# A change to a kernel

A Trainium2 kernel in raw Bass. Each change is traced through the code before it is run; then its result is given, and at the end why.

## The inputs

From the reference program:

~~~python
D_MODEL = 2048
BATCH = 1
SEQ = 256
DEPTH = 2
N_A = DEPTH // 2
N_B = DEPTH - N_A
DA_HEADS = 8
DA_HEAD_DIM = 128
DA_ROT = DA_HEAD_DIM // 4
DA_QKV = 3 * DA_HEADS * 2 * DA_HEAD_DIM
MLA_HEADS = 16
Q_LORA = 384
KV_LORA = 512
QK_NOPE = 128
QK_ROPE = 64
V_DIM = 128
D_FF = 4 * D_MODEL
ROPE_THETA = 500000.0
Q_BLOCK = 128
NORM_EPS = 1e-6
SUBLN_EPS = 1e-5
kernel_name = "yoco_diffattn_mla_hybrid"
_drawn_inputs = setup_inputs
def setup_inputs(seed: int = 0) -> dict:
    key = jax.random.key(seed)
    ks = jax.random.split(key, 24)
    f32 = jnp.float32
    def w(k, shape, fan_in):
        return jax.random.normal(k, shape, f32) * (fan_in ** -0.5)
    def gain(k, shape):
        return 1.0 + 0.02 * jax.random.normal(k, shape, f32)
    return {
        "x": jax.random.normal(ks[0], (BATCH, SEQ, D_MODEL), f32),
        "positions": jnp.broadcast_to(jnp.arange(SEQ, dtype=jnp.int32), (BATCH, SEQ)),
        "a_norm_g": gain(ks[1], (N_A, D_MODEL)),
        "a_w_qkv": w(ks[2], (N_A, D_MODEL, DA_QKV), D_MODEL),
        "a_lambda": 0.1 * jax.random.normal(ks[3], (N_A, 4, DA_HEAD_DIM), f32),
        "a_subln_g": gain(ks[4], (N_A, 2 * DA_HEAD_DIM)),
        "a_w_o": w(ks[5], (N_A, DA_HEADS * 2 * DA_HEAD_DIM, D_MODEL), DA_HEADS * 2 * DA_HEAD_DIM),
        "kv_in_norm_g": gain(ks[6], (D_MODEL,)),
        "w_dkv": w(ks[7], (D_MODEL, KV_LORA + QK_ROPE), D_MODEL),
        "kv_norm_g": gain(ks[8], (KV_LORA,)),
        "w_ukv": w(ks[9], (KV_LORA, MLA_HEADS * (QK_NOPE + V_DIM)), KV_LORA),
        "b_norm_g": gain(ks[10], (N_B, D_MODEL)),
        "b_w_dq": w(ks[11], (N_B, D_MODEL, Q_LORA), D_MODEL),
        "b_q_norm_g": gain(ks[12], (N_B, Q_LORA)),
        "b_w_uq": w(ks[13], (N_B, Q_LORA, MLA_HEADS * (QK_NOPE + QK_ROPE)), Q_LORA),
        "b_w_o": w(ks[14], (N_B, MLA_HEADS * V_DIM, D_MODEL), MLA_HEADS * V_DIM),
        "mlp_norm_g": gain(ks[15], (DEPTH, D_MODEL)),
        "w_up": w(ks[16], (DEPTH, D_MODEL, D_FF), D_MODEL),
        "w_down": w(ks[17], (DEPTH, D_FF, D_MODEL), D_FF),
        "final_norm_g": gain(ks[18], (D_MODEL,)),
    }
def setup_inputs(seed=0):
    import zlib
    import numpy as np
    out = dict(_drawn_inputs(seed))
    spreads = {}
    factors = {'a_subln_g': 4.101,
     'kv_in_norm_g': 8.0,
     'kv_norm_g': 8.0,
     'b_norm_g': 8.0,
     'b_q_norm_g': 8.0,
     'mlp_norm_g': 2.714,
     'final_norm_g': 2.868}
    for name, (base, spread) in spreads.items():
        noise = np.random.default_rng([zlib.crc32(name.encode()), seed]).standard_normal(out[name].shape)
        drawn = base * np.exp(spread * noise) if base else spread * noise
        out[name] = __import__('jax').numpy.asarray(drawn.astype(out[name].dtype))
    for name, factor in factors.items():
        out[name] = (out[name] * factor).astype(out[name].dtype)
    return out
~~~

## The kernel

This version passes the check below. Parts that the changes do not touch are left out, as marked.

~~~python
from contextlib import ExitStack
import concourse.bass as bass
import numpy as np
from concourse import mybir
F32 = mybir.dt.float32
F32R = mybir.dt.float32r
I32 = mybir.dt.int32
ALU = mybir.AluOpType
ACT = mybir.ActivationFunctionType
AX = mybir.AxisListType
P = 128
SEQ, D = 256, 2048
TT = SEQ // P
KC = D // P
NB = 512
DFF = 4 * D
DA_HEADS, DA_DIM, DA_ROT = 8, 128, 32
# ... lines 18 to 26 left out
QUARTERS = DFF // D
# ... lines 28 to 33 left out
B_MLP = [B_WO + JB, 0]
B_DKV = B_MLP[0] + 2 * JB * QUARTERS
# ... lines 36 to 39 left out
B_END = B_MLP[1] + 2 * JB * QUARTERS
U_UP, U_QUARTER = JB // 2, JB
U_WO = (2 * DA_PAIRS, DA_PAIRS)
U_MLP = [(U_WO[0] + 2, U_WO[1] + 2), None]
U_DKV = (U_MLP[0][0] + U_QUARTER * QUARTERS, U_MLP[0][1] + U_QUARTER * QUARTERS)
# ... lines 45 to 53 left out
DOWN_FIRST = ((0, 0), (0, 1), (1, 0), (1, 1))
DOWN_LAST = ((0, 3), (1, 3))
SUMS = {"T1": 1, "T3": 2, "T2": 3, "T4": 4}
def groups_of(l):
    made = [("up", l, 0, 1)]
    for q in range(QUARTERS - 1):
        made += [("first", l, q), ("down", l, q, 0), ("down", l, q, 1), ("up", l, q + 1, 0), ("up", l, q + 1, 1)]
    return made + [("first", l, QUARTERS - 1)]
# ... lines 62 to 68 stand in the diff
V_INIT, V_WO, V_MLP0, V_BWO, V_MLP1 = 0, 4, 8, 12, 16
TWO_PI = 2 * np.pi
def twelve_bit_parts(value, n):
    parts = []
    for _ in range(n):
        e = np.floor(np.log2(abs(value))) - 11
        part = np.trunc(value / 2.0 ** e) * 2.0 ** e
        parts.append(float(part))
# ... lines 77 to 90 left out
def trunk(nc, x, positions, a_w_qkv, a_lambda, a_w_o, w_dkv, w_ukv, b_w_dq, b_w_uq, b_w_o, w_up, w_down,
# ... lines 92 to 100 left out
    with ExitStack() as ctx:
# ... lines 102 to 105 left out
        def sem(name):
            return ctx.enter_context(nc.semaphore(name))
        xs = sb("xs", [P, TT, D])
# ... lines 109 to 118 left out
        xT = xs[:].rearrange("p t (c n) -> p (t c) n", c=KC // TT)
# ... lines 120 to 130 left out
        o_sb = sb("o_sb", [P, 2, TT, 2 * DA_DIM])
        up_sq = o_sb[:].rearrange("p a t n -> p (a t n)").rearrange("p (t n) -> p t n", t=TT)
        v_mla = o_sb[:].rearrange("p a t n -> p (a t n)").rearrange("p (t n) -> p t n", t=TT)
        junk = sb("junk", [P, 2, NB])
# ... lines 135 to 148 left out
        rs = sb("rs", [P, 5, TT])
# ... lines 150 to 190 left out
        down_shared = [half for both in (junk, o_sb) for half in (
# ... lines 192 to 195 left out
        lam_rows = o_sb[:, 0].rearrange("p t (a n) -> p (t a) n", a=2)
# ... lines 197 to 231 left out
        drained = [sem(f"drained{s}") for s in range(2)]
# ... lines 233 to 279 left out
        act_rebuilt = sem("act_rebuilt")
        form_step = sem("form_step")
        form_hi = sem("form_hi")
        form_lo = sem("form_lo")
        w_summed = sem("w_summed")
        extra_hi_ready = sem("extra_hi_ready")
        extra_lo_ready = sem("extra_lo_ready")
        pe_extra = sem("pe_extra")
        shared_copied = sem("shared_copied")
# ... lines 289 to 295 stand in the diff
        lat_rs = sem("lat_rs")
        ckv_ready = sem("ckv_ready")
        latT_done = sem("latT_done")
        latT_hi = sem("latT_hi")
        latT_lo = sem("latT_lo")
        krT_ready = sem("krT_ready")
        xg_ready = sem("xg_ready")
        y2_ready = sem("y2_ready")
        out_ready = [sem("out_ready0"), sem("out_ready1")]
        block = ctx.enter_context(nc.Block())
        @block.sync
        def _(sp):
# ... lines 308 to 346 left out
            for j in range(JB):
                sp.dma_start(xs[:, :, NB * j:NB * j + NB], x_tok[:, :, NB * j:NB * j + NB]).then_inc(x_in, 16)
# ... lines 349 to 352 left out
            def mlp(l):
                def up(q, j):
# ... lines 355 to 357 left out
                def move_quads(q, j):
                    n = JB * (QUARTERS * l + q) + j
# ... lines 360 to 366 left out
                def first_down(q):
                    b = B_MLP[l] + 2 * JB * q + JB
                    for k, (j, r) in enumerate(DOWN_FIRST + ((0, 2), (1, 2)) + DOWN_LAST):
# ... lines 370 to 373 left out
                def pair(q):
                    b = B_MLP[l] + 2 * JB * q + JB + 2
                    order = ((2, 0), (2, 1), (2, 2), (3, 2), (3, 0), (2, 3), (3, 3), (3, 1))
                    for i, (j, r) in enumerate(order):
                        src = W_DOWN[l][:, KC * q + 4 * r:KC * q + 4 * r + 4, NB * j:NB * j + NB]
                        quad(b + i // 4, i % 4, src, later=int(i in (0, 6)))
                def up_pair(q, i, after_pair=False):
                    b = B_MLP[l] + 2 * JB * q + 2 * i
                    order = ((0, 1), (0, 2), (0, 3), (0, 0), (1, 0), (1, 1), (1, 2), (1, 3))
                    for k, (j, r) in enumerate(order):
# ... lines 384 to 388 left out
                with sp.Fori(0, 2) as j:
                    up(0, j)
                up_pair(0, 1)
                for q in range(QUARTERS - 1):
# ... lines 393 to 396 left out
                q = QUARTERS - 1
# ... lines 398 to 425 left out
            for t in range(TT):
                for j in range(3 - t):
                    sp.wait_ge(out_ready[t], j + 1)
                    col = NB * (j if j < 2 else 3)
                    y = y_last[:, t, :] if j == 2 else xs[:, t, col:col + NB]
# ... lines 431 to 433 left out
        def _(pool):
# ... lines 435 to 445 left out
            def stream_scale(t):
                pool.wait_ge(xstat, 2 * t + 2)
                nc.gpsimd.tensor_tensor(rs[:, t, :], xms2[:, t, :], neg_half[:, 0:TT], ALU.pow).then_inc(rs_ready, 1)
# ... lines 449 to 451 left out
            def shared_sums_added(l, key, c0):
                nth = DOWN_SHARE[key]
                q = key[2]
                for s in range(2):
                    pool.wait_ge(drained[s], 2 * (U_MLP[l][s] + U_QUARTER * q + U_UP + c0 // 2 + 1))
                pool.wait_ge(shared_scaled, 2 * nth + 2)
                for t, both in enumerate((junk[:].rearrange("p a n -> p (a n)"), o_sb[:].rearrange("p a t n -> p (a t n)"))):
                    pool.dma_start(xs[:, t, NB * c0:NB * c0 + 2 * NB], both, accum_op=ALU.add).then_inc(shared_added, 16)
            def mlp_shared(l):
# ... lines 461 to 466 stand in the diff
            mlp_shared(0)
            stream_scale(2)
            for k in range(2):
                pool.wait_ge(lat_ms, k + 1)
                nc.gpsimd.tensor_tensor(lrs[:, k, :], lms[:, k, :], neg_half[:, 0:TT], ALU.pow).then_inc(lat_rs, 1)
            mlp_shared(1)
            for t in range(TT):
                pool.wait_ge(xstat, 11 + 2 * t)
                nc.gpsimd.tensor_tensor(rs[:, 4, t:t + 1], xms2[:, 4, t:t + 1], neg_half[:, 0:1], ALU.pow).then_inc(rs_ready, 1)
        @block.tensor
        def _(pe):
            mm, tr = nc.tensor.matmul, nc.tensor.transpose
            def wait_bank(s, uses, bank):
                if not (isinstance(uses, int) and uses == 0):
                    pe.wait_ge(drained[s], 2 * uses - 1 + bank)
# ... lines 482 to 536 left out
            def keep_busy(n):
                for _ in range(n):
                    mm(side[2][:, 0:P], junk[:, 0, 0:P], junk[:, 0, 0:P], start=True, stop=True)
# ... lines 540 to 589 left out
            def da_values(p, v_drained):
                pe.wait_ge(drained[0], v_drained)
# ... lines 592 to 763 left out
            def transpose_cq():
                pe.wait_ge(drained[0], 2 * (U_DKV[0] + 1))
# ... lines 766 to 798 left out
            def mla_scores(g, pr):
                pe.wait_ge(drained[1], 2 * (U_MLA[1] + 2 * g) + 2)
                pe.wait_ge(drained[0], 2 * (U_MLA[0] + 2 * g) + 2)
# ... lines 802 to 823 left out
            def mla_values(g, pr):
                pe.wait_ge(drained[0], 2 * (U_MLA[0] + 2 * g + 1) + 2)
# ... lines 826 to 883 left out
        def _(act):
# ... lines 885 to 920 left out
            def x_squares(v, s, uses):
                j = v % JB
                for t in range(TT):
                    act.wait_ge(drained[s], 2 * uses + t - 1)
# ... lines 925 to 927 left out
            def x_move(v):
                act.wait_ge(x_turns, v - JB + 1)
                act.wait_ge(xT_lo, 4 * v)
                for a in range(4):
                    act.dma_start(quads_moved[:, :, a, :], quads[32 * a:32 * a + 32, :]).then_inc(x_moves, 16)
            def x_hi(v, gain):
                act.wait_ge(x_moves, 64 * (v - JB) + 64)
                c = JB * (v % JB)
                high = opA[:, c:c + 4, 0, :].rearrange("p f (a n) -> p f a n", n=32)
                if gain is None:
                    fn(high, sqT, ACT.Copy).then_inc(xT_hi, 4)
                    return
                for k in range(4):
                    fn(high[:, k], sqT[:, k], ACT.Copy,
                       scale=gains[:, gain + c + k:gain + c + k + 1]).then_inc(xT_hi, 1)
# ... lines 943 to 982 left out
            def drain_scaled(b, s, dst, scale, n=NB):
                act.wait_ge(bank0_done, b + 1)
                for t in range(TT):
                    if t:
                        used(b)
                    fn(dst(t), acc[s][:, t, 0:n], ACT.Copy, scale=scale(t)).then_inc(drained[s], 1)
            def drain_qkv(b, s, dst, i=None):
# ... lines 990 to 992 left out
                drain_scaled(b, s, lambda t: dst[:, t, :], lambda t: rs[:, 0, t:t + 1])
            def drain_v(b, t):
# ... lines 995 to 998 left out
                fn(v_hl[:, 0, t, :], acc[0][:, t, :], ACT.Copy, scale=rs[:, 0, t:t + 1]).then_inc(v_hi, 1)
            def both(b0, n=2):
                return sides[:, b0:b0 + n, :].rearrange("p b (h t) -> p (b h) t", h=2)
            def copy_q(p, turned):
                act.wait_ge(qkT_done, 2 * p + 1)
                fn(q_first[:], turned[:, :, 0:P], ACT.Copy)
                fn(q_hi, turned[:, :, P:SEQ], ACT.Copy).then_inc(qkT_ready, 1)
            def copy_k(p):
                act.wait_ge(qkT_done, 2 * p + 2)
                fn(k_first[:], both(2)[:, :, 0:P], ACT.Copy)
                fn(k_hi, both(2), ACT.Copy).then_inc(qkT_ready, 1)
# ... lines 1010 to 1016 left out
            def copy_attnT(p, turned):
                for h in range(2):
                    act.wait_ge(attnT_done, 2 * p + h + 1)
                    fn(attnT_hl[:, 0, h, :], turned[h][:, 0:KEYS], ACT.Copy).then_inc(attnT_ready, 1)
# ... lines 1021 to 1039 left out
            def qkv(p, first, last=False):
# ... lines 1041 to 1074 left out
                if first:
                    split(b + 2, 2)
                    asides = {3: copy_q_drain_k}
                else:
                    drain_qkv(b + 1, 1, stage, 2 * p + 1)
                    split(b + 2, 2)
                    asides = {}
# ... lines 1082 to 1091 left out
                asides.update({6: copy_k_and_o, 9: drain_v_and_exps})
# ... lines 1093 to 1113 left out
            def mlp(l, v_in, v_out, nxt, squares_from):
                u = U_MLP[l]
                def hid_high(q, j):
                    act.wait_ge(sq_moves, 64 * (JB * (QUARTERS * l + q) + j) + 64)
                    fn(opB[:, 4 * j:4 * j + 4, 0, :].rearrange("p f (a n) -> p f a n", n=32), sqT,
                       ACT.Copy).then_inc(hid_hi, 1)
                def drain_up(j):
                    s = 1 - j
                    used(B_MLP[l] + j)
                    fn(squares, turn_order(acc[s][:].rearrange("p t n -> p (t n)")), ACT.Relu).then_inc(drained[s], 2)
                    act.wait_ge(drained[s], 2 * u[s] + 2)
# ... lines 1125 to 1129 left out
                def square_first(q, i):
                    act.wait_ge(drained[1], 2 * (u[1] + U_QUARTER * q + i) + 2)
                    fn(squares, turn_order(up_sq.rearrange("p t n -> p (t n)")), ACT.Relu).then_inc(relu_done, 2)
                    act.wait_ge(relu_done, 4 * UP_PAIR["up", l, q, i] + 2)
                    square()
                def square_second(q, i):
                    for t in range(TT):
                        act.wait_ge(drained[0], 2 * (u[0] + U_QUARTER * q + i) + t + 1)
                        fn(squares[:, 4 * t:4 * t + 4], turn_order(up_shared[2 * t + 1]), ACT.Relu).then_inc(relu_done, 1)
                    act.wait_ge(relu_done, 4 * UP_PAIR["up", l, q, i] + 4)
# ... lines 1140 to 1145 left out
                def copy_shared():
                    for k in range(4):
                        fn(down_shared[k], side[k], ACT.Copy).then_inc(shared_copied, 1)
                def scale_shared(key):
                    act.wait_ge(shared_sums, 4 * SHARE[key] + 4)
                    act.wait_ge(rs_ready, 2 * l + 2)
                    for t, both in enumerate((junk[:].rearrange("p a n -> p (a n)"), o_sb[:].rearrange("p a t n -> p (a t n)"))):
                        fn(both, both, ACT.Copy, scale=rs[:, 2 * l + 1, t:t + 1]).then_inc(shared_scaled, 1)
# ... lines 1154 to 1176 left out
                def first_down(q):
# ... lines 1178 to 1187 left out
                    for hf in range(4, 8):
                        split(b + 1, hf)
                        if hf == 5 and q < QUARTERS - 1:
# ... lines 1191 to 1194 left out
                def pair(q):
# ... lines 1196 to 1200 left out
                    scale_shared(("first", l, q))
# ... lines 1202 to 1206 left out
                    act.wait_ge(shared_added, 32 * DOWN_SHARE["first", l, q] + 32)
                    copy_shared()
                    split(b + 2, 2)
                def up_pair(q, i, after):
                    b = B_MLP[l] + 2 * JB * q + 2 * i
                    split(b, 3)
                    if after == "up":
                        square_second(q, i - 1)
                    split(b, 4)
                    if after == "up":
# ... lines 1217 to 1219 left out
                    if after == "down":
                        between = {"B22": lambda: scale_shared(("down", l, q - 1, 0))}
                    seven(GROUP["up", l, q, i], b, 6, (3, b), (0, b + 1), between)
# ... lines 1223 to 1225 left out
                    if after == "down":
                        act.wait_ge(shared_added, 32 * DOWN_SHARE["down", l, q - 1, 0] + 32)
# ... lines 1228 to 1235 left out
                def last_gains():
                    act.wait_ge(hid_lo, 2 * JB * 2 * QUARTERS)
                    act.dma_start(g_high, final_norm_g[D // 2:D].partition_broadcast(P)).then_inc(g_high_in, 16)
                body(B_MLP[l], {4: lambda: x_move(v_in + JB - 1), 7: lambda: x_hi(v_in + JB - 1, G_MLP[l])})
                drain_up(0)
                body(B_MLP[l] + 1, {3: lambda: form_high(x_forms[0], FORM_SETS * l), 6: lambda: hid_high(0, 0)})
                drain_up(1)
                up_pair(0, 1, "plain")
                for q in range(QUARTERS - 1):
                    first_down(q)
                    pair(q)
                    up_pair(q + 1, 0, "down")
                    up_pair(q + 1, 1, "up")
# ... lines 1249 to 1270 stand in the diff
                    else:
                        body(b, asides, nxt=nxt if j == JB - 1 else None)
                        x_squares(squares_from + j, s, u[s] + U_QUARTER * q + U_UP + j // 2 + 1)
            def last_squares(t):
                if t == 0:
                    act.wait_ge(x_last, 1)
                    fn(junk[:, 0, :], xs[:, 0, D - NB:D], ACT.Square, accum_out=xss[:, 4, 0, JB - 1:JB]).then_inc(xsq, 1)
                    return
                for k in range(2):
                    act.wait_ge(x_last, k + 3)
                    fn(junk[:, 1, last_cols[k]], xs[:, 1, D - NB + SEQ * k:D - NB + SEQ * (k + 1)], ACT.Square,
                       accum_out=xss_part[:, k:k + 1]).then_inc(xsq, 1)
            mlp(0, V_WO, V_MLP0, "dkv", V_MLP0)
            def latent(k, b, s, dst, n, c0):
                act.wait_ge(rs_ready, 3)
                used(b)
                for t in range(TT):
                    fn(dst[:, t, 0:n], acc[s][:, t, 0:n], ACT.Copy, scale=rs[:, 2, t:t + 1]).then_inc(drained[s], 1)
                for t in range(TT):
                    act.wait_ge(drained[s], 2 * U_DKV[s] + t + 1)
                    if k:
                        act.wait_ge(lat_ss, t + 1)
                    fn(junk[:, t, 0:n - c0], dst[:, t, c0:n], ACT.Square,
# ... lines 1294 to 1304 left out
            body(B_DKV, {4: lambda: x_move(V_MLP0 + JB - 1), 7: lambda: x_hi(V_MLP0 + JB - 1, None)}, kind="dkv", nxt="rq")
# ... lines 1306 to 1324 left out
            def mla_v(g):
                act.wait_ge(pe_halves, 8 * (B_MLA + g) + 8)
                fn(v_mla, acc[0][:], ACT.Copy).then_inc(drained[0], 2)
# ... lines 1328 to 1333 left out
            def mla_exps(g, pr):
                act.wait_ge(q_scaled, 2)
                for m in (2 * pr, 2 * pr + 1):
                    act.wait_ge(bias_ready, 4 * DA_PAIRS + 4 * g + m + 1)
                    for t, (c0, c1) in enumerate(((0, P), (P, KEYS))):
# ... lines 1339 to 1391 left out
            for t in range(TT):
# ... lines 1393 to 1395 left out
                fn(y, y, ACT.Copy, scale=rs[:, 4, t:t + 1]).then_inc(y2_ready, 1)
# ... lines 1397 to 1403 left out
        def _(dve):
            tt_, ts_, stt = nc.vector.tensor_tensor, nc.vector.tensor_scalar, nc.vector.scalar_tensor_tensor
# ... lines 1406 to 1441 left out
            def x_turn(v, s, added):
                dve.wait_ge(drained[s], added)
# ... lines 1444 to 1451 left out
            def x_lo(v, gain):
                c = JB * (v % JB)
                high, low = (opA[:, c:c + 4, i, :].rearrange("p f (a n) -> p f a n", n=32) for i in range(2))
                if gain is None:
                    dve.wait_ge(xT_hi, 4 * v + 4)
                    tt_(low, sqT, high.bitcast(F32), ALU.subtract).then_inc(xT_lo, 4)
                    return
                for k in range(4):
                    dve.wait_ge(xT_hi, 4 * v + k + 1)
                    stt(out=low[:, k], in0=sqT[:, k], scalar=gains[:, gain + c + k:gain + c + k + 1],
                        in1=high[:, k].bitcast(F32), op0=ALU.mult, op1=ALU.subtract).then_inc(xT_lo, 1)
            def stream_stats(t, squared):
                dve.wait_ge(xsq, 2 * JB * (t + 1))
                nc.vector.tensor_reduce(xms[:, t, :], xss[:, t, :, :], AX.X, ALU.add).then_inc(xstat, 1)
                dve.wait_ge(xstat, 2 * t + 1)
                ts_(xms2[:, t, :], xms[:, t, :], 1.0 / D, EPS, ALU.mult, ALU.add).then_inc(xstat, 1)
                if squared:
                    dve.wait_ge(xstat, 2 * t + 2)
                    nc.vector.reciprocal(rs[:, t, :], xms2[:, t, :]).then_inc(rs_ready, 1)
# ... lines 1471 to 1475 left out
            def angles():
                dve.wait_ge(small_in, 48)
                tt_(lam_rows[:, 0:4:2, :], lam_rows[:, 0:4:2, :], lam_rows[:, 1:4:2, :], ALU.mult).then_inc(lam_step, 1)
                step(nc.vector.tensor_copy(pos_f[:], pos_i[:]))
                dve.wait_ge(lam_step, 1)
                nc.vector.tensor_reduce(lam_s[:, 0:2], lam_rows[:, 0:4:2, :], AX.X, ALU.add).then_inc(lam_step, 1)
# ... lines 1482 to 1510 left out
            def other_gains():
                ts_(gains[:, G_SUB:G_END], gains[:, G_SUB:G_END], 1.0 - LAM_INIT, None, ALU.mult).then_inc(gains_ready, 1)
            def x_first_chunk(c):
                dve.wait_ge(xT_hi, c + 1)
                stt(out=opA[:, c, 1, :], in0=xT[:, c, :] if c else x0, scalar=gains[:, G_A + c:G_A + c + 1],
                    in1=opA[:, c, 0, :].bitcast(F32), op0=ALU.mult, op1=ALU.subtract).then_inc(xT_lo, 1)
# ... lines 1517 to 1519 left out
            def x_first_sum(i):
                quads = [xT[:, 4 * c:4 * c + 4, :].rearrange("p c t -> p (c t)") for c in (1, 2, 3, 0)]
                dve.wait_ge(xsq, 2 * i + 2)
                if i == 1:
                    tt_(sum_sb[:], quads[0], quads[1], ALU.add).then_inc(x_sums, 1)
                else:
                    dve.wait_ge(x_sums, i - 1)
                    tt_(sum_sb[:], sum_sb[:], quads[i], ALU.add).then_inc(x_sums, 1)
            def x_fold_sums():
                for k, n in enumerate((2 * SEQ, SEQ)):
                    dve.wait_ge(x_sums, 3 + k)
                    tt_(sum_sb[:, 0:n], sum_sb[:, 0:n], sum_sb[:, n:2 * n], ALU.add).then_inc(x_sums, 1)
            def first_stats():
                dve.wait_ge(xstat, 1)
                ts_(xms2[:, 0, :], side[3][:, 0:TT], 1.0 / D, EPS, ALU.mult, ALU.add).then_inc(xstat, 1)
# ... lines 1535 to 1537 left out
            nc.vector.memset(junk[:, 0, 0:P], 0.0).then_inc(zeros_ready, 1)
# ... lines 1539 to 1544 left out
            def rotate(view, cos, sin, heads, width, i, dest=None):
# ... lines 1546 to 1552 left out
                tt_(a, view, b(cos, 0, width), ALU.mult).then_inc(rope_parts, 1)
                tt_(c[:, :, :, 0:h], view[:, :, :, h:width], b(sin, 0, h), ALU.mult).then_inc(rope_parts, 1)
                tt_(c[:, :, :, h:width], view[:, :, :, 0:h], b(sin, h, width), ALU.mult).then_inc(rope_parts, 1)
                dve.wait_ge(rope_parts, 3 * i + 3)
                if dest is None:
                    tt_(view, a, c, ALU.add).then_inc(roped, 1)
                else:
                    shape = [P, TT, 2, width]
                    tt_(dest.rearrange("p t (h w) -> p t h w", h=2), a.to_broadcast(shape), c.to_broadcast(shape),
                        ALU.add).then_inc(roped, 1)
            def rope_qk(p, k):
                dve.wait_ge(drained[k], (4 if k == 0 else 2) * p + 2)
# ... lines 1565 to 1568 left out
            def softmax_bias(maps_before, m, bank, scale):
                dve.wait_ge(scores_done, maps_before + m + 1)
                tt_(prob[:, m, :], bank[:, 0:KEYS], mask[:], ALU.add).then_inc(masked, 1)
# ... lines 1572 to 1575 left out
                ts_(bias[:, m, :], nmax[:, m, :], -scale, None, ALU.mult).then_inc(bias_ready, 1)
            def both(b0, n=2):
# ... lines 1578 to 1589 left out
            def q_low(p, turned):
                dve.wait_ge(qkT_ready, 2 * p + 1)
                tt_(q_lo, turned[:, :, P:SEQ], q_hi.bitcast(F32), ALU.subtract).then_inc(qkT_lo, 1)
            def k_low(p):
                dve.wait_ge(qkT_ready, 2 * p + 2)
                tt_(k_lo, both(2), k_hi.bitcast(F32), ALU.subtract).then_inc(qkT_lo, 1)
# ... lines 1596 to 1610 left out
            def v_lo(p, t):
                dve.wait_ge(v_hi, TT * p + t + 1)
                stt(out=v_hl[:, 1, t, :], in0=acc[0][:, t, :], scalar=rs[:, 0, t:t + 1],
                    in1=v_hl[:, 0, t, :].bitcast(F32), op0=ALU.mult, op1=ALU.subtract).then_inc(drained[0], 1)
# ... lines 1615 to 1617 left out
            def da_weights(p):
# ... lines 1619 to 1621 left out
                ts_(rneg[:], rinv[:], neg_lam, None, ALU.mult).then_inc(rneg_ready, 1)
                tiles = [(h, t, c0, c1) for h in range(2) for t, (c0, c1) in enumerate(((0, P), (P, KEYS)))]
                for h, t, c0, c1 in tiles:
                    ts_(prob[:, 2 * h, c0:c1], prob[:, 2 * h, c0:c1], rinv[:, 2 * h, t:t + 1], None,
                        ALU.mult).then_inc(half_attn, 1)
                dve.wait_ge(rneg_ready, p + 1)
                for k, (h, t, c0, c1) in enumerate(tiles):
                    dve.wait_ge(half_attn, 4 * p + k + 1)
                    stt(out=attn[:, h, c0:c1], in0=prob[:, 2 * h + 1, c0:c1], scalar=rneg[:, 2 * h + 1, t:t + 1],
                        in1=prob[:, 2 * h, c0:c1], op0=ALU.mult, op1=ALU.add).then_inc(attn_ready, 1)
            def o_means(p):
                dve.wait_ge(oss_ready, p + 1)
                ts_(oms[:], oss[:], 1.0 / (2 * DA_DIM), SUB_EPS, ALU.mult, ALU.add).then_inc(oms_ready, 1)
# ... lines 1635 to 1648 left out
            def qkv(p, first, last=False):
# ... lines 1650 to 1686 left out
                if first:
                    split(b + 2, 2)
                    asides = {3: q_low_rope_k}
                else:
                    rope_qk(p, 1)
                    split(b + 2, 2)
                    asides = {3: lambda: o_turn(pv, (1,)), 4: lambda: o_turn(pv, (2,)), 5: lambda: o_turn(pv, (3,))}
# ... lines 1694 to 1724 left out
            def add_product(b, s, uses, cols):
                used(b)
                for t in range(TT):
                    tt_(xs[:, t, cols], acc[s][:, t, :], xs[:, t, cols], ALU.add).then_inc(drained[s], 1)
# ... lines 1729 to 1739 left out
            def mlp(l, v_in, v_out, nxt):
# ... lines 1741 to 1753 left out
                def combine(share, parts):
                    dve.wait_ge(shared_copied, 4 * share + 4)
                    p1, p5, q6, p7 = parts
                    for k, (o, a, b, op) in enumerate(((q6, q6, p1, ALU.subtract), (p5, p5, q6, ALU.add),
                                                       (q6, p7, q6, ALU.subtract), (p7, p5, p7, ALU.subtract))):
                        if k:
                            dve.wait_ge(shared_sums, 4 * share + k)
                        tt_(o, a, b, op).then_inc(shared_sums, 1)
                def sum_first(q, i):
                    dve.wait_ge(shared_sums, 4 * SHARE["up", l, q, i] + 3)
                    dve.wait_ge(sq_moves, 64 * (JB * (QUARTERS * l + q) + 2 * i))
                    if q and i == 0:
                        dve.wait_ge(shared_added, 32 * DOWN_SHARE["down", l, q - 1, 0] + 32)
                    tt_(up_sq, acc[1][:], junk[:], ALU.add).then_inc(drained[1], 2)
                def sum_second(q, i):
                    used(B_MLP[l] + 2 * JB * q + 2 * i + 1)
                    dve.wait_ge(shared_sums, 4 * SHARE["up", l, q, i] + 4)
                    for t in range(TT):
                        part = up_shared[2 * t + 1]
                        tt_(part, acc[0][:, t, :], part, ALU.add).then_inc(drained[0], 1)
                def with_norm_weight(j):
                    dve.wait_ge(*((g_out_in, 16) if j < 2 else (g_high_in, 16)))
                    for t in range(TT):
                        dve.wait_ge(xsq, 2 * (V_MLP1 + j) + t + 1)
                        y = xs[:, t, NB * j:NB * j + NB]
                        tt_(y, y, g_columns(j), ALU.mult).then_inc(xg_ready, 1)
                def add_scaled(b, s, prior, cols):
                    if b is not None:
                        used(b)
                    dve.wait_ge(drained[s], prior)
                    dve.wait_ge(rs_ready, 2 * l + 2)
                    for t in range(TT):
                        stt(out=xs[:, t, cols], in0=acc[s][:, t, :], scalar=rs[:, 2 * l + 1, t:t + 1],
                            in1=xs[:, t, cols], op0=ALU.mult, op1=ALU.add).then_inc(drained[s], 1)
# ... lines 1788 to 1805 left out
                def x_form_sums():
                    tt_(act_whole, opA[:, 0:4, 0, :].bitcast(F32), opA[:, 0:4, 1, :].bitcast(F32),
                        ALU.add).then_inc(act_rebuilt, 1)
# ... lines 1809 to 1822 left out
                def seven(group, b, hf0, own, other, lows_before, after):
# ... lines 1824 to 1830 left out
                    tt_(w_sum, b11, b12, ALU.add).then_inc(w_summed, 1)
                    after["first sum"]()
                    dve.wait_ge(w_summed, n + 1)
                    tt_(b12, b12, b22, ALU.add).then_inc(w_summed, 1)
# ... lines 1835 to 1840 left out
                    tt_(b22, w_sum, b22, ALU.add).then_inc(w_summed, 1)
# ... lines 1842 to 1844 left out
                    tt_(w_sum, b22, b21, ALU.add).then_inc(w_summed, 1)
# ... lines 1846 to 1856 left out
                def first_down(q):
                    b, key = B_MLP[l] + 2 * JB * q + JB, ("first", l, q)
                    uses = [u[s] + U_QUARTER * q + U_UP for s in range(2)]
# ... lines 1860 to 1868 left out
                    seven(GROUP[key], b + 1, 0, (0, b + 1), (1, b + 1), 8 * b + 3,
                          {"first sum": after_first, "second sum": lambda: split(b, 7), "B11": lambda: hid_low(q, JB - 1)})
                    split(b + 1, 4)
                    if q < QUARTERS - 1:
# ... lines 1873 to 1875 left out
                    if q < QUARTERS - 1:
# ... lines 1877 to 1879 left out
                    if q:
                        dve.wait_ge(shared_added, 32 * DOWN_SHARE["first", l, q - 1] + 32)
# ... lines 1882 to 1886 left out
                def pair(q):
                    b = B_MLP[l] + 2 * JB * q + JB + 2
                    uses = [u[s] + U_QUARTER * q + U_UP + 1 for s in range(2)]
                    seven(GROUP["down", l, q, 0], b, 4, (2, b), (3, b), 8 * b + 3, {"first sum": lambda: split(b, 3),
                                                                                          "T2": lambda: combine(SHARE["first", l, q], down_shared)})
                    split(b + 1, 0)
                    seven(GROUP["down", l, q, 1], b + 1, 2, (1, b + 1), (2, b + 1), 8 * b + 8,
                          {"first sum": lambda: split(b + 1, 1)})
                    split(b + 1, 6)
                    split(b + 1, 7)
                    if q:
                        dve.wait_ge(shared_added, 32 * DOWN_SHARE["down", l, q - 1, 0] + 32)
                    dve.wait_ge(pe_halves, 8 * b + 14)
                    add_scaled(None, 1, 2 * uses[1], slice(2 * NB, 3 * NB))
# ... lines 1901 to 1914 stand in the diff
                        sum_second(q, i - 1)
                    split(b, 3)
                    def after_first():
                        up_turn(q, 2 * i - 1)
                        split(b, 4)
                        if follows == "up":
                            hid_low(q, 2 * i - 2)
                    after = {"first sum": after_first, "second sum": lambda: split(b, 5), "T4": lambda: hid_low(q, 2 * i - 1)}
                    if follows == "down":
                        combine(SHARE["down", l, q - 1, 0], down_shared)
                        split(b, 4)
                        after = {"first sum": lambda: split(b, 5)}
                    seven(GROUP["up", l, q, i], b, 6, (3, b), (0, b + 1), 8 * b + 3, after)
                    for hf in range(2, 6):
                        split(b + 1, hf)
                    combine(SHARE["up", l, q, i], up_shared)
# ... lines 1931 to 1936 left out
                body(B_MLP[l], {7: lambda: x_lo(v_in + JB - 1, G_MLP[l]), 8: lambda: stream_stats(2 * l + 1, True),
# ... lines 1938 to 1940 left out
                for q in range(QUARTERS - 1):
                    sum_second(q, 1)
                    first_down(q)
                    pair(q)
                    up_pair(q + 1, 0, "down")
                    up_pair(q + 1, 1, "up")
                q = QUARTERS - 1
                sum_second(q, 1)
# ... lines 1949 to 1966 stand in the diff
                for j in range(2, JB):
# ... lines 1968 to 1977 stand in the diff
                            if hf == 4:
                                with_norm_weight(j - 1)
                        continue
                    body(b, asides, nxt=nxt if j == JB - 1 else None)
                    add_scaled(b, s, 2 * (u[s] + U_QUARTER * q + U_UP + j // 2), slice(NB * j, NB * j + NB))
                    if v_out is not None and j == JB - 1:
                        turned(j)
            mlp(0, V_WO, V_MLP0, "dkv")
            def latent_stats(k, width):
                dve.wait_ge(lat_ss, 2 * k + 2)
                ts_(lms[:, k, :], lss[:, k, :], 1.0 / width, EPS, ALU.mult, ALU.add).then_inc(lat_ms, 1)
            def latent_lo(buf, c0, n, bank, before, gain):
                for c in range(n):
                    dve.wait_ge(latT_hi, before + min(n, 2 * (c // 2) + 2))
                    b, col = bank(c)
                    stt(out=buf[:, c0 + c, 1, :], in0=b[:, col:col + SEQ], scalar=gains[:, gain + c:gain + c + 1],
                        in1=buf[:, c0 + c, 0, :].bitcast(F32), op0=ALU.mult, op1=ALU.subtract).then_inc(latT_lo, 1)
            body(B_DKV, {7: lambda: x_lo(V_MLP0 + JB - 1, None), 8: lambda: stream_stats(2, False)},
# ... lines 1996 to 1999 left out
            dve.wait_ge(drained[0], 2 * (U_DKV[0] + 1))
# ... lines 2001 to 2006 left out
            def score_scales():
                dve.wait_ge(lat_rs, 2)
                for k, scale in enumerate((MLA_SCALE, -MLA_SCALE)):
                    ts_(q_scale[:, k, :], lrs[:, 1, :], scale, None, ALU.mult).then_inc(q_scaled, 1)
                dve.wait_ge(q_scaled, 2)
            def mla_rope(g):
# ... lines 2013 to 2019 left out
                tt_(a, view, b(cosB, 0, ROPE), ALU.mult).then_inc(rope_sums, 1)
                tt_(c[:, :, :, 0:h], view[:, :, :, h:ROPE], b(sinB, 0, h), ALU.mult).then_inc(rope_sums, 1)
                tt_(c[:, :, :, h:ROPE], view[:, :, :, 0:h], b(sinB, h, ROPE), ALU.mult).then_inc(drained[1], 2)
                dve.wait_ge(rope_sums, 2 * g + 2)
                dve.wait_ge(drained[1], 2 * (U_MLA[1] + 2 * g + 1) + 2)
                tt_(stage[:, :, 0:4 * ROPE].rearrange("p t (h w) -> p t h w", h=4), a, c, ALU.add).then_inc(roped, 1)
            def mla_softmax(g, pr):
                maps = 4 * DA_PAIRS + 4 * g
                for m in (2 * pr, 2 * pr + 1):
                    dve.wait_ge(scores_done, maps + m + 1)
                    tt_(prob[:, m, :], side[m][:, 0:KEYS], mask[:], ALU.add).then_inc(masked, 1)
# ... lines 2031 to 2034 left out
                    tt_(bias[:, m, :], nmax[:, m, :], q_scale[:, 1, :], ALU.mult).then_inc(bias_ready, 1)
            def mla_weights(g, pr):
                for m in (2 * pr, 2 * pr + 1):
# ... lines 2038 to 2040 left out
                    for t, (c0, c1) in enumerate(((0, P), (P, KEYS))):
                        ts_(prob[:, m, c0:c1], prob[:, m, c0:c1], rinv[:, m, t:t + 1], None,
                            ALU.mult).then_inc(attn_ready, 1)
            def mla_k_lo(g):
                dve.wait_ge(k_ready, 2 * g + 2)
                tt_(k_lo, acc[1][:].rearrange("p b (h t) -> p (b h) t", h=2), k_hi.bitcast(F32),
                    ALU.subtract).then_inc(drained[1], 2)
            def mla_q_lo(g):
                dve.wait_ge(q_ready, 2 * g + 2)
                tt_(q_lo, acc[0][:].rearrange("p b (h t) -> p (b h) t", h=2)[:, :, P:SEQ], q_hi.bitcast(F32),
                    ALU.subtract).then_inc(drained[0], 2)
# ... lines 2052 to 2102 left out
            nc.vector.tensor_reduce(xms[:, 4, :], xss[:, 4, :, 0:JB - 1], AX.X, ALU.add).then_inc(xstat, 1)
            dve.wait_ge(xstat, 9)
            ts_(xms_most[:], xms[:, 4, :], 1.0 / D, EPS, ALU.mult, ALU.add).then_inc(xstat, 1)
            def add_last(t, bank, part, k):
                x_part = xs[:, t, D - NB + part.start:D - NB + part.stop]
                dve.wait_ge(last_tile, k)
                stt(out=x_part, in0=bank, scalar=rs[:, 3, t:t + 1], in1=x_part, op0=ALU.mult,
                    op1=ALU.add).then_inc(x_last, 1)
            def with_gain(t, part, k):
                columns = slice(D - NB + part.start, D - NB + part.stop)
                dve.wait_ge(x_last, k)
                tt_(y_last[:, t, part], xs[:, t, columns], g_columns(JB - 1)[:, part], ALU.mult).then_inc(xg_ready, 1)
            def scaled(t, squares, most, k):
                dve.wait_ge(xsq, 2 * (V_MLP1 + JB - 1) + k)
                dve.wait_ge(xstat, 9 + k)
                ts_(xms2[:, 4, t:t + 1], squares, 1.0 / D, most, ALU.mult, ALU.add).then_inc(xstat, 1)
                dve.wait_ge(rs_ready, 5 + t)
                dve.wait_ge(xg_ready, 2 * (JB - 1) + k)
                for y in (xs[:, t, 0:NB], xs[:, t, NB:2 * NB], y_last[:, t, :]):
                    ts_(y, y, rs[:, 4, t:t + 1], None, ALU.mult).then_inc(out_ready[t], 1)
# ... lines 2123 to 2132 left out
            ts_(xms_part[:], xss_part[:, 0:1], 1.0 / D, xms_most[:, 1:2], ALU.mult, ALU.add).then_inc(xstat, 1)
# ... lines 2134 to 2153 left out
~~~

## The check

Each version is built for the chip and then run in the instruction-level simulator with its race detector on. The run must end, and the outputs must be finite and agree with the reference within bounds. A version can fail by a data race, a semaphore race, a deadlock, NaN or inf, wrong values, a read of memory that it has not written, or a refusal by the build. The simulator fills memory that was never written with NaN and refuses most reads of bytes that still belong to an earlier tile. The race detector takes semaphore waits and drains, with what follows from them, as order. Queue order serves between TensorE's matmuls and transposes, except in the row-tile case below; on another engine it does not order a compute instruction's write after an earlier compute instruction's read, whatever the distance. It also counts as data races, when nothing orders them, two engines on one PSUM bank and 32-partition quadrant, reads included; two matmuls from different row tiles of one tiling mode into one bank and quadrant; and two Pool instructions in which different Q7 cores both read or both write the same 16 partitions, the cores being counted from each operand's start partition. A wait on an engine's compute instruction covers its earlier compute instructions. Most reads of SBUF or PSUM bytes last written under another tensor's name are refused, padding included.

## Change 1, to the kernel above

~~~diff
--- before.py
+++ after.py
@@ -62,7 +62,7 @@
 GROUP = {key: n for n, key in enumerate(groups_of(0) + groups_of(1))}
 SHARE = {key: n for n, key in enumerate(key for key in GROUP if key[0] != "down" or key[3] == 0)}
 UP_PAIR = {key: n for n, key in enumerate(key for key in GROUP if key[0] == "up")}
-DOWN_SHARE = {key: n for n, key in enumerate(key for key in SHARE if key[0] != "up" and key[2] < QUARTERS - 1)}
+DOWN_SHARE = {key: n for n, key in enumerate(key for key in SHARE if key[0] != "up")}
 FORM_SETS = 2 + 2 * (QUARTERS - 1)
 def extra_number(group, form):
     return 3 * group + IN_EXTRA.index(form)
@@ -289,7 +289,6 @@
         shared_sums = sem("shared_sums")
         shared_scaled = sem("shared_scaled")
         shared_added = sem("shared_added")
-        last_added = sem("last_added")
         relu_done = sem("relu_done")
         lat_ss = sem("lat_ss")
         lat_ms = sem("lat_ms")
@@ -461,6 +460,7 @@
                 for q in range(QUARTERS - 1):
                     shared_sums_added(l, ("first", l, q), 0)
                     shared_sums_added(l, ("down", l, q, 0), 2)
+                shared_sums_added(l, ("first", l, QUARTERS - 1), 0)
             stream_scale(0)
             with pool.Fori(0, DA_PAIRS) as p:
                 sub_norm(p)
@@ -1249,22 +1249,28 @@
                 q = QUARTERS - 1
                 first_down(q)
                 def first_squares():
-                    act.wait_ge(last_added, 2 * l + 2)
+                    act.wait_ge(shared_added, 32 * DOWN_SHARE["first", l, q] + 32)
                     for j in range(2):
                         s = (j + 1) % 2
                         x_squares(squares_from + j, s, u[s] + U_QUARTER * q + U_UP + 1)
+                def last_share():
+                    scale_shared(("first", l, q))
+                def first_moved():
+                    x_hi(v_out, None)
+                    x_move(v_out + 1)
+                def second_moved():
+                    x_hi(v_out + 1, None)
                 for j in range(2, JB):
                     b, s = B_MLP[l] + 2 * JB * q + JB + j, (j + 1) % 2
                     asides = {}
                     if v_out is not None and j == 2:
-                        asides = {6: lambda: x_move(v_out), 9: lambda: x_hi(v_out, None)}
+                        asides = {5: last_share, 10: lambda: x_move(v_out)}
                     elif v_out is not None:
-                        asides = {3: lambda: x_move(v_out + 1), 6: lambda: x_hi(v_out + 1, None),
-                                  7: lambda: x_move(v_out + 2), 10: lambda: x_hi(v_out + 2, None)}
+                        asides = {4: first_moved, 6: second_moved, 8: lambda: x_move(v_out + 2), 10: lambda: x_hi(v_out + 2, None)}
                     elif j == 2:
-                        asides = {5: last_gains}
+                        asides = {4: last_gains, 5: last_share}
                     if j == 2:
-                        asides[8] = first_squares
+                        asides[9] = first_squares
                     if l == 1 and j == JB - 1:
                         for hf in range(3, 8):
                             split(b, hf)
@@ -1901,14 +1907,6 @@
                     for hf in range(3):
                         split(b + 2, hf)
                     add_scaled(b + 1, 0, 2 * uses[0], slice(3 * NB, 4 * NB))
-                def last_share_added():
-                    key = ("first", l, QUARTERS - 1)
-                    dve.wait_ge(shared_sums, 4 * SHARE[key] + 4)
-                    for s in range(2):
-                        dve.wait_ge(drained[s], 2 * (u[s] + U_QUARTER * (QUARTERS - 1) + U_UP + 1))
-                    for t, both in enumerate((junk[:].rearrange("p a n -> p (a n)"), o_sb[:].rearrange("p a t n -> p (a t n)"))):
-                        stt(out=xs[:, t, 0:2 * NB], in0=both, scalar=rs[:, 2 * l + 1, t:t + 1],
-                            in1=xs[:, t, 0:2 * NB], op0=ALU.mult, op1=ALU.add).then_inc(last_added, 1)
                 def up_pair(q, i, follows):
                     b = B_MLP[l] + 2 * JB * q + 2 * i
                     if follows == "up":
@@ -1949,18 +1947,11 @@
                 first_down(q)
                 def turned(j):
                     s = (j + 1) % 2
-                    dve.wait_ge(last_added, 2 * l + 2)
+                    dve.wait_ge(shared_added, 32 * DOWN_SHARE["first", l, q] + 32)
                     x_turn(v_out + j, s, 2 * (u[s] + U_QUARTER * q + U_UP + j // 2 + 1))
-                def share_added():
-                    last_share_added()
-                    if v_out is not None:
-                        turned(0)
-                def second_turned():
+                def first_lowered():
                     x_lo(v_out, None)
-                    turned(1)
-                def third_turned():
                     turned(2)
-                    x_lo(v_out + 1, None)
                 def weighted():
                     with_norm_weight(0)
                     with_norm_weight(1)
@@ -1968,10 +1959,10 @@
                     b, s = B_MLP[l] + 2 * JB * q + JB + j, (j + 1) % 2
                     asides = {}
                     if j == 2:
-                        asides = {3: lambda: combine(SHARE["first", l, q], down_shared), 4: share_added,
-                                  10: weighted if l else second_turned}
+                        asides = {3: lambda: combine(SHARE["first", l, q], down_shared),
+                                  9: weighted if l else lambda: turned(0)}
                     elif l == 0:
-                        asides = {6: third_turned, 10: lambda: x_lo(v_out + 2, None)}
+                        asides = {3: lambda: turned(1), 5: first_lowered, 7: lambda: x_lo(v_out + 1, None), 10: lambda: x_lo(v_out + 2, None)}
                     if l == 1 and j == JB - 1:
                         for hf in range(3, 8):
                             split(b, hf)
~~~

### Trace

1. Hunks in diff order.
- `DOWN_SHARE` loses its `key[2] < QUARTERS - 1` filter, so it numbers 7 shares a layer instead of 6.
- Semaphore `last_added` is removed.
- Pool: `mlp_shared` gains `shared_sums_added(l, ("first", l, QUARTERS - 1), 0)`, an accumulating DMA from `junk` and `o_sb` into `xs[:, t, 0:1024]`.
- ScalarE: `first_squares` waits on `shared_added`; `last_share`, `first_moved` and `second_moved` are new; aside keys move for j = 2 and j = 3.
- VectorE: `last_share_added` is removed.
- VectorE: `turned` waits on `shared_added`; `share_added`, `second_turned` and `third_turned` go, and `first_lowered` comes.
- VectorE: aside keys become 3 and 9 for j = 2, and 3, 5, 7, 10 for j = 3 of layer 0.

2. Numbering. By `groups_of`, the non-"up" keys of layer 0 are first 0, down 0, first 1, down 1, first 2, down 2, first 3, numbered 0 to 6. Layer 1 takes 7 to 13. Pool issues them in that order: three pairs, then the added call. `shared_scaled` gets 2 per share and `shared_added` 32 per share. The last share of layer 0 waits `shared_scaled >= 14` and completes at `shared_added = 224`. `32 * DOWN_SHARE[...] + 32` is 32*6+32 = 224. The counts agree, provided that each share is scaled exactly once and in this order; ScalarE's queue keeps the order.

3. Can two shares in flight blur `shared_added`? The Trainium skill's DMA page warns that two DMAs on one semaphore can satisfy an early count. Here the waits ask for the full total of both DMAs of a share. The preceding share, down 2, is awaited by ScalarE in `up_pair` under `if after == "down"`, before first 3 is scaled. So 224 can only mean that everything has landed.

4. The waits that left with `last_share_added`: `shared_sums >= 4*SHARE+4`, and `drained[s] >= 2*(u[s] + U_QUARTER*3 + U_UP + 1)`. The first is now in `scale_shared`; the second is in `shared_sums_added` with c0 // 2 = 0, the same number. The first two column blocks of `xs` are therefore drained before the accumulate. `scale_shared` also waits `rs_ready >= 2*l + 2`, which covers `rs[:, 2*l+1]`. VectorE's j = 2 and j = 3 adds touch columns 1024 to 2047, outside the DMA's 0 to 1023.

5. Is `junk` overwritten while the DMA still reads it? `first_squares` starts with the full `shared_added` wait, and the `x_squares` after the j = 2 body is later on ScalarE. `last_share` at key 5 comes before it. The layer 1 `weighted` call on VectorE waits for `xsq`, which those squares raise, so it is behind the DMA as well. These accesses are ordered.

6. j = 2, layer 0. VectorE key 3 combines; ScalarE key 5 scales; Pool adds. VectorE key 9 runs `turned(0)`, which waits 224 and turns `xs` for v = 8. ScalarE key 9 squares, and key 10 runs `x_move(8)`: `x_turns >= 5` from VectorE's key 9, and `xT_lo >= 32`, the earlier sets. In each case a later key on one engine waits for an earlier key on the other. No cycle appears in j = 2.

7. j = 3, layer 0, ScalarE key 4: `first_moved` does `x_hi(8)` and then `x_move(9)`. `x_hi(8)` waits `x_moves >= 64*4+64 = 320`, which the j = 2 DMAs supply. It raises `xT_hi` from 32 to 36.
`x_move(9)` then executes `act.wait_ge(x_turns, 6)` and `act.wait_ge(xT_lo, 36)`. The first comes from `turned(1)` at VectorE key 3. The second needs the increment of 4 by `x_lo(8)`: initial chunks give 16 and v = 4 to 7 give 16, hence 32, and `x_lo(8)` makes 36.

8. Where is `x_lo(8)` now? Only in `first_lowered`, at VectorE key 5 of the same j = 3 body. Formerly it was in `second_turned` at key 10 of j = 2, before ScalarE's key 3 `x_move(9)`. So ScalarE at key 4 now waits for VectorE at key 5.

9. Can VectorE reach key 5 while ScalarE stands at key 4? The bodies of `body` and `split` are left out. The printed inline form is `for hf in range(3, 8): split(b, hf)` followed by `if hf == 4: with_norm_weight(j - 1)`, and in ScalarE's `first_down`, `split(b + 1, hf)` followed by `if hf == 5`: an aside follows the split of its number, on both engines.
On that reading ScalarE has issued splits 3 and 4 and stands before split 5. VectorE must execute split 5 before its key 5 aside.

10. Does VectorE's split 5 need ScalarE's split 5? The split lines are not printed. Every printed operand split has ScalarE write the rounded high part and VectorE subtract that high part to make the low one: `fn(high, sqT, ACT.Copy)` with `tt_(low, sqT, high.bitcast(F32), ALU.subtract)`, and `fn(k_hi, ...)` with `tt_(k_lo, both(2), k_hi.bitcast(F32), ALU.subtract)`. `seven` on VectorE also counts `lows_before`. If weights follow this form, VectorE's split 5 waits for ScalarE's high half 5.
The cycle is then: ScalarE `x_move(9)` waits `xT_lo >= 36`; VectorE's `x_lo(8)` stands behind its split 5; split 5 waits for ScalarE's split 5; that stands behind `x_move(9)`.

11. Would the other convention, aside before split on both, save it? ScalarE would stop before split 4, and VectorE needs split 4 before key 5: the same cycle one half earlier. Only a mixed convention, or a low half independent of ScalarE, would avoid it.

12. Remaining j = 3 keys. ScalarE key 8 `x_move(10)` needs `xT_lo >= 40` from `x_lo(9)` at VectorE key 7, and `x_turns >= 7` from `turned(2)` at key 5: both earlier keys. `x_hi(10)` and `x_lo(10)` are both at key 10, VectorE after ScalarE. Key 4 is the only inverted pair.

13. Operands: the accumulating DMA is issued from `pool`, where accumulation is allowed, and its `both` views are those already used for the other shares.

14. Forecast. The transfer of the last share to Pool closes on its counts and waits. The inversion in j = 3 of layer 0 does not close: ScalarE key 4 needs VectorE key 5, with a split between them. It is met on every schedule, as both queues run in order, so a hang in layer 0 is the expected first failure. The uncertainty lies in the unprinted `split` and `body`.

Verdict before the run: it deadlocks (chance of passing: 14 in 100).

### Result

The version deadlocked.

~~~text
DeadlockException: Deadlock detected!
simulate(): machine quiescent with 44 timeline(s) still parked — deadlock:
  core 0 I-1219: parked on SemWait { wait: SyncWait { sync_type: semaphore, id: 157, ant_name: Some("xstat"), wait_mode: sem_ge_imm, wait_value: Some(6), wait_reg: None }, receive_overhead_ns: 35 }
  core 0 I-12875: parked on SemWait { wait: SyncWait { sync_type: semaphore, id: 154, ant_name: Some("xT_lo"), wait_mode: sem_ge_imm, wait_value: Some(36), wait_reg: None }, receive_overhead_ns: 4 }
  core 0 I-16799: parked on SemWait { wait: SyncWait { sync_type: semaphore, id: 144, ant_name: Some("hi_ready"), wait_mode: sem_ge_imm, wait_value: Some(382), wait_reg: None }, receive_overhead_ns: 7 }
  core 0 I-5982: parked on SemWait { wait: SyncWait { sync_type: semaphore, id: 145, ant_name: Some("lo_ready"), wait_mode: sem_ge_imm, wait_value: Some(382), wait_reg: None }, receive_overhead_ns: 29 }
[cut]
~~~

## Trying a fix

Steps 7 to 10 found it: the parked wait `xT_lo` >= 36 is `x_move(9)` in `first_moved`, ahead of `x_lo(8)` at VectorE key 5. The waits `hi_ready` and `lo_ready` >= 382 likely count half 5 of that body. The repair must put `x_lo(8)` before `x_move(9)`.

~~~diff
--- before.py
+++ after.py
@@ -1256,7 +1256,4 @@
                 def last_share():
                     scale_shared(("first", l, q))
-                def first_moved():
-                    x_hi(v_out, None)
-                    x_move(v_out + 1)
                 def second_moved():
                     x_hi(v_out + 1, None)
@@ -1267,5 +1264,6 @@
                         asides = {5: last_share, 10: lambda: x_move(v_out)}
                     elif v_out is not None:
-                        asides = {4: first_moved, 6: second_moved, 8: lambda: x_move(v_out + 2), 10: lambda: x_hi(v_out + 2, None)}
+                        asides = {3: lambda: x_hi(v_out, None), 4: lambda: x_move(v_out + 1), 6: second_moved,
+                                  8: lambda: x_move(v_out + 2), 10: lambda: x_hi(v_out + 2, None)}
                     elif j == 2:
                         asides = {4: last_gains, 5: last_share}
@@ -1951,6 +1949,6 @@
                     x_turn(v_out + j, s, 2 * (u[s] + U_QUARTER * q + U_UP + j // 2 + 1))
                 def first_lowered():
+                    turned(1)
                     x_lo(v_out, None)
-                    turned(2)
                 def weighted():
                     with_norm_weight(0)
@@ -1963,5 +1961,5 @@
                                   9: weighted if l else lambda: turned(0)}
                     elif l == 0:
-                        asides = {3: lambda: turned(1), 5: first_lowered, 7: lambda: x_lo(v_out + 1, None), 10: lambda: x_lo(v_out + 2, None)}
+                        asides = {3: first_lowered, 5: lambda: turned(2), 7: lambda: x_lo(v_out + 1, None), 10: lambda: x_lo(v_out + 2, None)}
                     if l == 1 and j == JB - 1:
                         for hf in range(3, 8):
~~~

ScalarE key 3 raises `xT_hi` to 36, VectorE key 3 then turns set 9 and raises `xT_lo` to 36, and ScalarE key 4 moves set 9. `turned(2)` at key 5 follows that move. No total changes, and VectorE after ScalarE at one key is a pattern already used at key 10. The risk is a left-out wait in `x_turn` or `body`, or a race around the new accumulating transfer, which the hang hid. Chance of passing: 77 in 100.

The patched version passed the check.

The pass confirms that putting `x_lo(8)` before `x_move(9)` ends the hang, with `split` and `body` still unprinted; the patched version was not run on a chip. The patch cures the fault and keeps the last share on Pool. It gives up the slots chosen for `x_hi(8)` and `x_lo(8)`, now both at key 3. Delaying `x_move(9)` on ScalarE is another place to mend. The hunks were not tested apart.

## Why change 1 failed

The rule comes from the code: two in-order engines must not each wait for an increment that stands behind the other's wait. Before the change, `second_turned` ran VectorE's `x_lo(v_out, None)` at key 10 of the j = 2 body, ahead of ScalarE's `x_move(v_out + 1)` at key 3 of j = 3. If `split` is as steps 9 and 10 read it, a chip would hang as well; the version was not run there.

The trace in hindsight. Steps 7 to 10 decided it. Steps 9 to 11 rested on the unprinted `split` and `body`; the parked `hi_ready` 382 supports their reading that the low half waits for the high half. The parked `xstat` 6 is Pool's `stream_scale(2)`, which follows `mlp_shared(0)`, so it fits step 2: Pool had issued all seven layer 0 shares. The patched version leaves the share transfer of steps 2 to 5 unchanged, so its pass supports those closures in the simulator.

To carry over. When asides move between numbered slots of bodies that two engines run in step, list for each wait the slot of its increment on the other engine, and check that nothing the other engine must pass before that increment, split or aside, needs an increment that the waiting engine issues only after its wait.
